# A change to a kernel

A Trainium2 kernel in raw Bass for eight cores. Each change is traced through the code before it is run; then its result is given, and at the end why.

## The inputs

From the reference program:

~~~python
D_MODEL = 1024
BATCH = 16
SEQ = 2048
DEPTH = 1
DEC_BATCH = 16
DEC_SEQ = 64
PAST_LEN = 4096
CHUNK = 64
N_MEM = 256
H_A = 8
DH_A = 64
BAND_CHUNKS = 8
WIN_A = BAND_CHUNKS * CHUNK
REL_CLIP = 128
H_B = 4
DH_B = 64
H_M = 4
DH_M = 128
D_A = H_A * DH_A
D_B = H_B * 2 * DH_B
D_M = H_M * DH_M
N_BRANCH = 3
D_IN = 3 * D_A + 3 * D_B + D_M + N_BRANCH * D_MODEL
D_FF = 2816
CONV_W = 3
Q_BLOCK = 128
EPS = 1e-6
NEG_INF = -1e30
def setup_inputs(seed: int = 0) -> dict:
    key = jax.random.key(seed)
    ks = iter(jax.random.split(key, 40))
    def nrm(shape, scale=1.0):
        return jax.random.normal(next(ks), shape, jnp.float32) * scale
    a_buf = min(WIN_A, PAST_LEN)
    return {
        "x_prompt": nrm((BATCH, SEQ, D_MODEL)),
        "x_sample": nrm((DEC_BATCH, DEC_SEQ, D_MODEL)),
        "mem_prompt": nrm((BATCH, N_MEM, D_MODEL)),
        "cache_a_k": nrm((DEPTH, DEC_BATCH, a_buf, H_A, DH_A)),
        "cache_a_v": nrm((DEPTH, DEC_BATCH, a_buf, H_A, DH_A)),
        "cache_b_k": nrm((DEPTH, DEC_BATCH, PAST_LEN, H_B, 2 * DH_B)),
        "cache_b_v": nrm((DEPTH, DEC_BATCH, PAST_LEN, H_B, 2 * DH_B)),
        "cache_mem_k": nrm((DEPTH, DEC_BATCH, N_MEM, H_M, DH_M)),
        "cache_mem_v": nrm((DEPTH, DEC_BATCH, N_MEM, H_M, DH_M)),
        "state_ffn_conv": nrm((DEPTH, DEC_BATCH, CONV_W - 1, D_FF)),
        "g_mix": 1.0 + nrm((DEPTH, D_MODEL), 0.02),
        "w_in": nrm((DEPTH, D_MODEL, D_IN), D_MODEL ** -0.5),
        "b_gate": nrm((DEPTH, N_BRANCH * D_MODEL), 0.02),
        "rel_bias": nrm((DEPTH, H_A, 2 * REL_CLIP + 1), 0.1),
        "lam_q": nrm((DEPTH, 2, DH_B), 0.1),
        "lam_k": nrm((DEPTH, 2, DH_B), 0.1),
        "g_sub": 1.0 + nrm((DEPTH, 2 * DH_B), 0.02),
        "g_mem": 1.0 + nrm((DEPTH, D_MODEL), 0.02),
        "w_mem_kv": nrm((DEPTH, D_MODEL, 2 * D_M), D_MODEL ** -0.5),
        "w_oa": nrm((DEPTH, D_A, D_MODEL), D_A ** -0.5),
        "w_ob": nrm((DEPTH, D_B, D_MODEL), D_B ** -0.5),
        "w_om": nrm((DEPTH, D_M, D_MODEL), D_M ** -0.5),
        "w_out": nrm((DEPTH, D_MODEL, D_MODEL), D_MODEL ** -0.5),
        "g_ffn": 1.0 + nrm((DEPTH, D_MODEL), 0.02),
        "w_up": nrm((DEPTH, D_MODEL, 2 * D_FF), D_MODEL ** -0.5),
        "w_conv": nrm((DEPTH, CONV_W, D_FF), CONV_W ** -0.5),
        "b_conv": nrm((DEPTH, D_FF), 0.02),
        "w_down": nrm((DEPTH, D_FF, D_MODEL), D_FF ** -0.5),
        "g_final": 1.0 + nrm((D_MODEL,), 0.02),
    }
~~~

## The kernel

This version passes the check below. Parts that the changes do not touch are left out, as marked.

~~~python
import numpy as np
from contextlib import ExitStack
import concourse.bass as bass
import concourse.mybir as mybir
from concourse.bass_utils import run_bass_kernel_spmd
F32 = mybir.dt.float32
BF16 = mybir.dt.bfloat16
AF = mybir.ActivationFunctionType
ALU = mybir.AluOpType
AX = mybir.AxisListType
D = 1024
KD = 8
SEQ = 2048
TS = 512
NSTEP = SEQ // TS
DFF = 2816
NFF = 22
LPAST = 4096
EPS = 1e-6
LAM_INIT = 0.2
# ... lines 21 to 27 stand in the diff
class Signal:
    def __init__(self, handle):
        self.handle = handle
        self.count = 0
class Values:
# ... lines 33 to 43 left out
    def up(self, name, *events):
        s = self.sema(name)
        s.count += 1
        for ev in events:
            self.events[ev] = (name, s.count)
        return s.handle, 1
    def up_dma(self, name, *events):
        s = self.sema(name)
        s.count += 16
        for ev in events:
            self.events[ev] = (name, s.count)
        return s.handle, 16
    def also(self, name, event):
        self.events[event] = (name, self.sema(name).count)
    def has(self, *event):
        return self.known is not None and event in self.known.events
    def number(self, kind, key):
        of = self.numbers.setdefault(kind, {})
        of[key] = len(of)
        return of[key]
    def count(self, kind):
        return len(self.numbers.get(kind, {}))
    def of(self, kind, key):
        return self.numbers[kind][key]
# ... lines 68 to 72 left out
    def wait_ge(self, *event):
        if self.values.known is None:
            return
        name, value = self.values.known.events[event]
        if self.passed.get(name, 0) < value:
            self.passed[name] = value
            self.e.wait_ge(self.values.sema(name).handle, value)
# ... lines 80 to 88 left out
def program(nc, es, v):
    pe, act, dve, pool, sp = [Engine(e, v) for e in (nc.tensor, nc.scalar, nc.vector, nc.gpsimd, nc.sync)]
    def din(name, shape):
        return nc.dram_tensor(name, list(shape), F32, kind="ExternalInput").ap()
    def dout(name, shape):
        return nc.dram_tensor(name, list(shape), F32, kind="ExternalOutput").ap()
# ... lines 95 to 130 left out
    hT = sb("hT", [128, KD, TS], BF16)
# ... lines 132 to 141 left out
    stg = sb("stg", [128, 3, 512], F32)
# ... lines 143 to 147 left out
    psall = es.enter_context(nc.psum_tensor("ps", [128, 8, 512], F32))
    ps = [psall[:, i, :] for i in range(8)]
# ... lines 150 to 153 left out
    SAMPLE = 8
    prompt = lambda n: n < SAMPLE
    ntok = lambda n: TS if prompt(n) else 128
    tiles = lambda n: [(i * 128, 128) for i in range(4)] if prompt(n) else [(0, 64), (64, 64)]
    last_t = lambda n: prompt(n) and n % 4 == 3
# ... lines 159 to 169 left out
    load_no = {key: w for w, key in enumerate(loads)}
# ... lines 171 to 177 left out
    def wview(n, key, c0, K, ncol):
        return ring[:, load_no[(n, key)] % NRING, c0:c0 + K * ncol].rearrange("p (k c) -> p k c", k=K)
# ... lines 180 to 193 left out
    def cast_slot(e, by, w):
        idx = w
        if w >= len(SLOT_KEYS):
            return
        for x, (ix, c0, c1) in enumerate(pieces):
            if ix != idx or cast_by_act(c0) != (by == "a"):
                continue
            e.wait_ge("landed", x)
            if w >= NRING:
                e.wait_ge("slot", w - NRING)
                e.wait_ge("kept", w - NRING)
            dst = ring[:, w % NRING, c0:c1].rearrange("p (a c) -> p a c", c=512)
            if by == "a":
                act.e.activation(out=dst, in_=home(x, c1 - c0), func=AF.Copy).then_inc(*v.up("a_cast", ("cast", x), ("cast_a", idx)))
            else:
                dve.e.tensor_copy(out=dst, in_=home(x, c1 - c0)).then_inc(*v.up("d_cast", ("cast", x), ("cast_d", idx)))
    def s_pieces(idx):
        for x, (ix, c0, c1) in enumerate(pieces):
            if ix == idx:
                if x >= NHOME:
                    sp.wait_ge("cast", x - NHOME)
                sp.e.dma_start(out=home(x, c1 - c0), in_=wslots[idx, :, c0:c1].rearrange("p (a c) -> p a c", c=512)
                               ).then_inc(*v.up_dma("landed%d" % (x % NHOME), ("landed", x)))
    def s_keep(idx):
        c = slot_cols(SLOT_KEYS[idx])
        for by in ("cast_a", "cast_d"):
            sp.wait_ge(by, idx)
        sp.e.dma_start(out=wscr[idx, :, 0:c], in_=ring[:, idx % NRING, 0:c]).then_inc(*v.up_dma("kept%d" % (idx % NRING), ("kept", idx)))
    def begin(key):
        g = v.number("gemm", key)
        if g >= 7:
            pe.wait_ge("free", g - 7)
        return ps[g % 7]
    def all_free():
        g = v.count("gemm")
        for j in range(max(0, g - 7), g):
            pe.wait_ge("free", j)
# ... lines 231 to 237 left out
        kind, n, i = key[0], key[1], key[2]
# ... lines 239 to 243 left out
    def pool_copies(key):
        return staged(key) and key[0] in ("tva", "tvb", "tmv")
    def t_norm(kind, n, i, tsz):
# ... lines 247 to 249 left out
        if w:
            pe.wait_ge("bank7", w - 1)
# ... lines 252 to 262 left out
    def s_ahead(n, i):
        k = ahead_no[(n, i)]
        if k >= 3:
            pn, pi = ahead[k - 3]
            sp.wait_ge("xn", norm_no[("mix", pn, pi)])
        for f in (6, 7):
            sp.wait_ge("m", n - 1, f)
        if k % 3:
            sp.wait_ge("ffn", n - 1, NFF - 1)
        c0, tsz = tiles(n)[i]
        src = xp[n // 4, (n % 4) * TS + c0:(n % 4) * TS + c0 + tsz, :] if prompt(n) else xs[i, :, :]
        sp.e.dma_start(out=x_rows("mix", n, i)[0:tsz, :], in_=src).then_inc(*v.up_dma("ahead%d" % (k % 3), ("xin", "mix", n, i)))
# ... lines 275 to 277 left out
        if kind in ("mix", "mem"):
# ... lines 279 to 291 left out
    def a_hT(kind, n, i, c0, tsz):
        u = norm_no[(kind, n, i)]
        if by_act(i):
            act.wait_ge("tr", u)
            act.e.activation(out=hT[:, :, c0:c0 + tsz], in_=psT.rearrange("p (k c) -> p k c", k=KD)[:, :, 0:tsz],
                             func=AF.Copy).then_inc(*v.up("a_hT", ("hT", u), ("bank7", v.of("bank7", ("norm", u)))))
# ... lines 298 to 306 left out
    def d_hT(kind, n, i, c0, tsz):
        u = norm_no[(kind, n, i)]
        if not by_act(i):
            dve.wait_ge("tr", u)
            dve.e.tensor_copy(out=hT[:, :, c0:c0 + tsz], in_=psT.rearrange("p (k c) -> p k c", k=KD)[:, :, 0:tsz]
                              ).then_inc(*v.up("d_hT", ("hT", u), ("bank7", v.of("bank7", ("norm", u)))))
    def t_wait_hT(kind, n):
        for i in range(4 if kind == "mem" else len(tiles(n))):
            pe.wait_ge("hT", norm_no[(kind, n, i)])
    def a_stage(key, bk, tsz, ncol, dst):
        s = v.of("stg", key)
        if by_act(key[2]):
            act.wait_ge("full", key)
            if s >= 3:
                act.wait_ge("stored", s - 3)
                if v.has("vcopy", s - 3):
                    act.wait_ge("vcopy", s - 3)
            act.e.activation(out=stg[0:tsz, s % 3, 0:ncol], in_=bk[0:tsz, 0:ncol], func=AF.Copy
                             ).then_inc(*v.up("a_stg", ("stg", s), ("ev", key), freed(key)))
        act.wait_ge("stg", s)
        act.e.dma_start(out=dst, in_=stg[0:tsz, s % 3, 0:ncol]).then_inc(*v.up_dma("stored%d" % (s % 3), ("stored", s)))
    def d_stage(key, bk, tsz, ncol):
        s = v.of("stg", key)
        if not by_act(key[2]):
            dve.wait_ge("full", key)
            if s >= 3:
                dve.wait_ge("stored", s - 3)
                if v.has("vcopy", s - 3):
                    dve.wait_ge("vcopy", s - 3)
            dve.e.tensor_copy(out=stg[0:tsz, s % 3, 0:ncol], in_=bk[0:tsz, 0:ncol]
                              ).then_inc(*v.up("d_stg", ("stg", s), ("ev", key), freed(key)))
    def p_copy(key, dst, tsz):
        s = v.of("stg", key)
        pool.wait_ge("stg", s)
        pool.e.tensor_copy(out=dst, in_=stg[0:tsz, s % 3, :].rearrange("p (h d) -> p h d", h=dst.shape[1])).then_inc(*v.up("p_vcopy", ("vcopy", s), ("vrow", key)))
    def t_fm(key, wv, c0, K, rhs, ncols, kpart=128):
# ... lines 343 to 346 left out
    def t_tm(key, lhs, tsz, wv, ncol, K, waits=None):
        bk = begin(key)
        for k in range(K):
            if waits is not None:
# ... lines 351 to 353 left out
    def t_slot(n, key):
        w = load_no[(n, key)]
        if w < len(SLOT_KEYS):
            pe.wait_ge("cast_a", w)
            pe.wait_ge("cast_d", w)
        else:
            pe.wait_ge("ring", w)
    def t_slot_done(n, key):
        v.also("pe_gemm", ("slot", load_no[(n, key)]))
    def t_mem():
# ... lines 364 to 367 left out
        wv = wview(("mem", 0), ("mem", 0), 0, KD, 512)
# ... lines 369 to 375 left out
        wv = wview(("mem", 0), ("mem", 1), 0, KD, 512)
# ... lines 377 to 380 left out
    def a_mem():
# ... lines 382 to 385 left out
        for c in (0, 2):
            act.wait_ge("full", ("mk", 0, c))
            act.e.activation(out=mkT[:, c, :], in_=bank(("mk", 0, c))[:, :], func=AF.Copy
                             ).then_inc(*v.up("a_ev", ("ev", ("mk", 0, c)), freed(("mk", 0, c))))
        for kind, out in (("tmk", pm_k), ("tmv", pm_v)):
# ... lines 391 to 394 left out
    def d_mem():
# ... lines 396 to 398 left out
        cast_slot(dve, "d", 2)
        for c in (1, 3):
            dve.wait_ge("full", ("mk", 0, c))
            dve.e.tensor_copy(out=mkT[:, c, :], in_=bank(("mk", 0, c))[:, :]
                              ).then_inc(*v.up("d_ev", ("ev", ("mk", 0, c)), freed(("mk", 0, c))))
        for kind in ("tmk", "tmv"):
            if kind == "tmv":
                cast_slot(dve, "d", 3)
            for i in range(4):
                d_stage((kind, 0, i), bank((kind, 0, i)), 128, 512)
    def p_mem():
        for i in range(4):
            pool.e.dma_start(out=xt[:, i, :], in_=memp[i // 2, (i % 2) * 128:(i % 2 + 1) * 128, :]
                             ).then_inc(*v.up_dma("xin%d" % i, ("xin", "mem", 0, i)))
        pool.wait_ge("xn", norm_no[("mem", 0, 3)])
        pool.e.dma_start(out=gb[:, 2, :], in_=g4[3, :, :]).then_inc(*v.up_dma("gain2", ("gain", "fin", 0)))
# ... lines 415 to 418 left out
    def p_load_x(n, i):
        c0, tsz = tiles(n)[i]
        src = xp[n // 4, (n % 4) * TS + c0:(n % 4) * TS + c0 + tsz, :] if prompt(n) else xs[i, :, :]
# ... lines 422 to 425 left out
        pool.e.dma_start(out=xt[0:tsz, i, :], in_=src).then_inc(*v.up_dma("xin%d" % i, ("xres", n, i), *([("xin", "mix", 0, i)] if n == 0 else [])))
    def fm_dst(kind, n, c):
        if kind == "ka":
            return kaT[:, c, (n % 2) * TS:(n % 2) * TS + TS] if prompt(n) else kaT[:, c, 0:128]
        if kind == "kb":
            return kbT[:, c, (n % 4) * TS:(n % 4 + 1) * TS] if prompt(n) else kbT[:, c, 0:128]
        return U[:, {"qa": 0, "qb": 4, "qm": 8}[kind] + c, 0:ntok(n)]
    def tm_dram(kind, n, i):
        if not prompt(n):
            return {"tka": sa_k, "tva": sa_v}[kind][i, 448:512, :] if kind in ("tka", "tva") else {"tkb": sb_k, "tvb": sb_v}[kind][i, :, :]
        b, r = n // 4, (n % 4) * TS + i * 128
        if kind in ("tka", "tva"):
            return {"tka": pa_k, "tva": pa_v}[kind][b, i * 128:(i + 1) * 128, :]
# ... lines 439 to 445 stand in the diff
        return out
    def t_proj(n):
        t_wait_hT("mix", n)
        for kind, g, fm, tm in proj_parts(n):
            t_slot(n, ("in", g))
            wv = wview(n, ("in", g), 0, KD, 512)
            if fm:
                for c in range(4):
                    t_fm((kind, n, c), wv, c * 128, KD, lambda k: hT[:, k, 0:ntok(n)], ntok(n))
            if tm:
                for i, (c0, tsz) in enumerate(tiles(n)):
                    key = ("t" + kind, n, i)
                    if staged(key):
                        v.number("stg", key)
                    t_tm(key, lambda k: hT[:, k, c0:c0 + tsz], tsz, wv, 512, KD)
            t_slot_done(n, ("in", g))
    def a_proj(n):
        for kind, g, fm, tm in proj_parts(n):
            if n == 0:
                cast_slot(act, "a", load_no[(0, ("in", g))] + 2)
            if fm:
                for c in (0, 2):
                    act.wait_ge("full", (kind, n, c))
                    act.e.activation(out=fm_dst(kind, n, c), in_=bank((kind, n, c))[:, 0:ntok(n)], func=AF.Copy
                                     ).then_inc(*v.up("a_ev", ("ev", (kind, n, c)), freed((kind, n, c))))
            if tm:
                for i, (c0, tsz) in enumerate(tiles(n)):
                    key = ("t" + kind, n, i)
                    if staged(key):
                        a_stage(key, bank(key), tsz, 512, tm_dram("t" + kind, n, i))
                    elif by_act(i):
                        act.wait_ge("full", key)
                        act.e.activation(out=va[:, (4 * n + i) % 8, :, 0:64], in_=bank(key).rearrange("p (h d) -> p h d", h=8), func=AF.Copy
                                         ).then_inc(*v.up("a_ev", ("vrow", key), freed(key)))
    def d_proj(n):
        for kind, g, fm, tm in proj_parts(n):
            if n == 0:
                cast_slot(dve, "d", load_no[(0, ("in", g))] + 2)
            if fm:
                for c in (1, 3):
                    dve.wait_ge("full", (kind, n, c))
                    dve.e.tensor_copy(out=fm_dst(kind, n, c), in_=bank((kind, n, c))[:, 0:ntok(n)]
                                      ).then_inc(*v.up("d_ev", ("ev", (kind, n, c)), freed((kind, n, c))))
            if tm:
                for i, (c0, tsz) in enumerate(tiles(n)):
# ... lines 491 to 493 left out
                    elif not by_act(i):
                        dve.wait_ge("full", key)
                        dve.e.tensor_copy(out=va[:, (4 * n + i) % 8, :, 0:64], in_=bank(key).rearrange("p (h d) -> p h d", h=8)
                                          ).then_inc(*v.up("d_ev", ("vrow", key), freed(key)))
    def p_proj(n):
        if n == 1:
            pool.wait_ge("cast", len(pieces) - 1)
# ... lines 501 to 513 stand in the diff
    def items(n):
        t, out = n % 4, []
        for h in range(4):
            out.append(("M", h, 0, 0, 0, TS, h, True, True))
        for h in range(4):
            ks = [(4 * t + j, 128 * j) for j in range(4)] + [(kt, 0) for kt in range(4 * t)]
            for x, (kt, q0) in enumerate(ks):
                out.append(("B", h, kt, 0, q0, TS, 4 + h, x == 0, x == len(ks) - 1))
        for c in range(4):
            js = [j for j in (4, 5, 6, 7, 3, 2, 1, 0) if 4 * t - 4 + j >= 0]
            for x, j in enumerate(js):
                q0, q1 = (0, 128 * (j + 1)) if j <= 3 else (128 * (j - 4), TS)
                out.append(("A", c, 4 * t - 4 + j, j, q0, q1, 8 + c, x == 0, x == len(js) - 1))
        return out
    UNITS = [("M", h) for h in range(4)] + [("B", h) for h in range(4)] + [("A", c) for c in range(4)]
    def ends(its):
        return {it[6]: i for i, it in enumerate(its) if it[8]}
    def at(its, i, late):
        return [u for u, last in ends(its).items() if last + (late if isinstance(late, int) else late[UNITS[u][0]]) == i]
    TURN = {"A": 2, "B": 5, "M": 2}
    EMPTY = {"A": 3, "B": 6, "M": 3}
    def diag(it, n):
        return it[0] == "B" and it[2] >= 4 * (n % 4)
    def o_block(kind, i, x):
        if kind == "A":
            return i // 2, (i % 2) * 130 + x * 65
        if kind == "M":
            return i // 2, (i % 2) * 129
        return (2 * i + x) // 3, ((2 * i + x) % 3) * 129
# ... lines 543 to 548 stand in the diff
        if i >= 2:
            pe.wait_ge("exp", n, i - 2)
        if kind == "M":
            pe.wait_ge("ev", ("qm", n, h))
            for x in range(2):
                m = pe.e.matmul(ps[s + x][:, 0:TS], lhsT=mkT[:, h, (2 * (n // 4) + x) * 128:(2 * (n // 4) + x + 1) * 128], rhs=U[:, 8 + h, :], start=True, stop=True)
# ... lines 555 to 560 stand in the diff
                m = pe.e.matmul(ps[s + x][:, q0:q1], lhsT=kT, rhs=U[r, h + (0 if kind == "A" else 4), q0:q1], start=True, stop=True)
        m.then_inc(*v.up("pe_qk", ("qk", n, i)))
    def t_pv(n, its, i, opened):
        kind, h, kt, j, q0, q1, u, first, last = its[i]
        w = v.number("pT", (n, i))
        if first:
            for b in range(O_BANKS[kind]):
# ... lines 568 to 573 stand in the diff
                b, c0 = o_block(kind, qt, x)
                vv = {"A": lambda: va[:, kt % 8, 2 * h + x, 0:65], "B": lambda: vb[:, kt, h, 0:129], "M": lambda: mv[:, 2 * (n // 4) + x, h, 0:129]}[kind]()
                fresh = (u, b) not in opened
                opened.add((u, b))
                m = pe.e.matmul(o_bank(n, u, b)[:, c0:c0 + vv.shape[1]], lhsT=pT[:, w % 4, x, qt * 128:(qt + 1) * 128], rhs=vv,
                                start=fresh, stop=last, skip_group_check=True)
        m.then_inc(*v.up("pe_pv", ("pv", n, i), ("pfree", w), *([("o", n, u)] if last else [])))
    def t_turn(n, u):
        w = v.number("bank7", ("ot", n, u))
        pe.wait_ge("onorm", n, u)
        pe.wait_ge("bank7", w - 1)
        for i in range(4):
            m = pe.e.transpose(out=psT[:, i * 128:(i + 1) * 128], in_=onorm[:, u % 2, i, :], identity=ident[:, :])
        m.then_inc(*v.up("pe_turn", ("turn", n, u)))
    def t_attn(n):
        its = items(n)
        if n == 0:
            pe.wait_ge("setup_d")
            pe.wait_ge("setup_p")
# ... lines 593 to 604 stand in the diff
        for i in range(len(its) + 6):
            if i < len(its):
# ... lines 607 to 612 stand in the diff
        for g in range(v.count("obank") - 3, v.count("obank")):
            pe.wait_ge("ofree", g)
    def a_exp(n, its, i):
        kind, h, kt, j, q0, q1, u, first, last = its[i]
        w, s = v.of("pT", (n, i)), 2 * (i % 2)
        act.wait_ge("qk", n, i)
        if w >= 4:
# ... lines 620 to 622 left out
        own = [("p", n, i)] if kind == "M" or kind == "B" and not diag(its[i], n) else []
# ... lines 624 to 627 left out
        o = kt - 4 * (n % 4) + 12
        if h == 0 and q0 < 256:
            act.e.activation(out=p(q0, 256), in_=sc(q0, 256), func=AF.Exp, bias=biasB0[:, 0, o:o + 1], scale=0.125)
        c0, bias = (max(q0, 256), biasB0[:, 1, o:o + 1]) if h == 0 else (q0, biasB[:, h, o:o + 1])
        act.e.activation(out=p(c0, TS), in_=sc(c0, TS), func=AF.Exp, bias=bias, scale=0.125
# ... lines 633 to 638 stand in the diff
            for u in at(its, i, 4):
                if UNITS[u][0] == "B":
                    r = ssb[:, u % 2, :]
                    act.wait_ge("ssq_b", n, u)
                    act.e.activation(out=r, in_=r, func=AF.Ln, bias=EPS, scale=1.0 / 128.0).then_inc(*v.up("a_sq", ("lnsq_b", n, u)))
                    act.wait_ge("lnsq_b", n, u)
                    act.e.activation(out=r, in_=r, func=AF.Exp, scale=-0.5).then_inc(*v.up("a_sq", ("rsub", n, u)))
    def d_mask(n, its, i):
        kind, h, kt, j, q0, q1, u, first, last = its[i]
        p = pT[:, v.of("pT", (n, i)) % 4, :, :]
# ... lines 649 to 653 left out
        elif kind == "A" and j >= 3:
# ... lines 655 to 658 left out
    def d_norm(n, u):
        kind, h = UNITS[u]
        slot = u % 2
        dve.wait_ge("o", n, u)
        if n or u >= 2:
            dve.wait_ge("turn", *((n, u - 2) if u >= 2 else (n - 1, u + 10)))
        first = [v.of("obank", (n, u, b)) for b in range(O_BANKS[kind])]
        if kind != "B":
            wd, ch = (65, 2) if kind == "A" else (129, 1)
            for b in range(2):
                blk = o_bank(n, u, b)[:, 0:2 * ch * wd].rearrange("p (e d) -> p e d", d=wd)
                z = zr[:, slot, b * 2 * ch:(b + 1) * 2 * ch]
                dve.e.reciprocal(out=z, in_=blk[:, :, wd - 1]).then_inc(*v.up("d_z", ("rz", n, u, b)))
                dve.wait_ge("rz", n, u, b)
                dve.e.tensor_tensor(out=onorm[:, slot, 2 * b:2 * b + 2, :].rearrange("p i (x d) -> p (i x) d", d=wd - 1), in0=blk[:, :, 0:wd - 1],
                                    in1=z.rearrange("p (e o) -> p e o", o=1).broadcast_to([128, 2 * ch, wd - 1]), op=ALU.mult
                                    ).then_inc(*v.up("d_on", ("ofree", first[b]), *([("onorm", n, u)] if b else [])))
            return
        d = wk[:, 3 + slot, :].rearrange("p (i d) -> p i d", i=4)
        blk = lambda i, x: o_bank(n, u, o_block("B", i, x)[0])[:, o_block("B", i, x)[1]:o_block("B", i, x)[1] + 129]
        for b in range(3):
            e = 2 if b == 2 else 3
            z = o_bank(n, u, b)[:, 0:e * 129].rearrange("p (e d) -> p e d", d=129)[:, :, 128]
            dve.e.reciprocal(out=zr[:, slot, 3 * b:3 * b + e], in_=z).then_inc(*v.up("d_z", ("rz", n, u, b)))
        dve.wait_ge("rz", n, u, 2)
        dve.e.tensor_scalar(out=zl[:, slot, :], in0=zr[:, slot, :].rearrange("p (i x) -> p i x", x=2)[:, :, 1], scalar1=nlam[:, 0:1], scalar2=None, op0=ALU.mult
                            ).then_inc(*v.up("d_z", ("zl", n, u)))
        for i in range(4):
            dve.e.tensor_scalar(out=d[:, i, :], in0=blk(i, 0)[:, 0:128], scalar1=zr[:, slot, 2 * i:2 * i + 1], scalar2=None, op0=ALU.mult
                                ).then_inc(*v.up("d_sub", ("o0", n, u, i)))
        dve.wait_ge("zl", n, u)
        for i in range(4):
            dve.wait_ge("o0", n, u, i)
            more = {0: [("ofree", first[0])], 2: [("ofree", first[1])], 3: [("ofree", first[2]), ("diff", n, u)]}.get(i, [])
            dve.e.scalar_tensor_tensor(out=d[:, i, :], in0=blk(i, 1)[:, 0:128], scalar=zl[:, slot, i:i + 1], in1=d[:, i, :],
# ... lines 694 to 698 left out
    def d_sub_b(n, u):
        d = wk[:, 3 + u % 2, :].rearrange("p (i d) -> p i d", i=4)
        dve.wait_ge("rsub", n, u)
        dve.wait_ge("ssq_b", n, u)
        for i in range(4):
            m = dve.e.scalar_tensor_tensor(out=onorm[:, u % 2, i, :], in0=d[:, i, :], scalar=ssb[:, u % 2, i:i + 1], in1=gsubr[:, :],
                                           op0=ALU.mult, op1=ALU.mult)
# ... lines 706 to 711 stand in the diff
            if i < len(its):
# ... lines 713 to 718 stand in the diff
            for u in at(its, i, 4):
                if UNITS[u][0] == "B":
                    d_sub_b(n, u)
            for u in at(its, i, EMPTY):
                dve.wait_ge("turn", n, u)
                dst = (omT, obT, oaT)[u // 4][:, u % 4, :]
                dve.e.tensor_copy(out=dst, in_=psT[:, 0:512]).then_inc(*v.up("d_oT", ("oT", n, u), ("bank7", v.of("bank7", ("ot", n, u)))))
# ... lines 726 to 731 stand in the diff
                pool.e.memset(pT[0:64, v.of("pT", (n, i)) % 4, :, cc:cc + 64], 0.0).then_inc(*v.up("p_mask", ("p", n, i)))
            if kind == "B" and last:
                d = wk[:, 3 + u % 2, :]
                if u > 4:
                    pool.wait_ge("ssq_b", n, u - 1)
                pool.wait_ge("diff", n, u)
                pool.e.tensor_tensor(out=wk[:, 5, :], in0=d, in1=d, op=ALU.mult).then_inc(*v.up("p_sq", ("sq_b", n, u)))
    def items_sm(bb):
        return [("M", h, 0, mt, 0, 64, h, mt == 0, mt == 1) for h in range(4) for mt in range(2)]
# ... lines 741 to 747 left out
    def t_qk_m(its, i, tag, qc):
        kind, h, m, mt, q0, q1, u, first, last = its[i]
        if i >= 3:
            pe.wait_ge("exp", tag, i - 3)
        pe.e.matmul(ps[4 + i % 3][:, 0:q1], lhsT=mkT[:, h, mt * 128:(mt + 1) * 128], rhs=U[:, 8 + h, qc:qc + q1], start=True, stop=True
                    ).then_inc(*v.up("pe_qk", ("qk", tag, i)))
    def t_pv_m(its, i, tag):
        kind, h, m, mt, q0, q1, u, first, last = its[i]
        w = v.number("pT", (tag, i))
        bo, bz = ps[2 * (u % 2)], ps[2 * (u % 2) + 1]
        pe.wait_ge("p", tag, i)
        if first and u >= 2:
            pe.wait_ge("on", tag, u - 2)
        pe.e.matmul(bo[:, 0:q1], lhsT=mv[:, mt, h, 0:128], rhs=pT[:, w % 4, 0, 0:q1], start=first, stop=last, skip_group_check=True)
        pe.e.matmul(bz[:, 0:q1], lhsT=ones[:, :], rhs=pT[:, w % 4, 0, 0:q1], start=first, stop=last, skip_group_check=True
                    ).then_inc(*v.up("pe_pv", ("pv", tag, i), ("pfree", w), *([("oz", tag, u)] if last else [])))
    def t_sq(tag, h, ncols):
        w = v.number("bank7", ("sq", tag, h))
        pe.wait_ge("sq", tag, h)
        pe.wait_ge("bank7", w - 1)
        pe.e.matmul(ps[7][:, 0:ncols], lhsT=onesf[:, :], rhs=wk[:, 5, 0:ncols], start=True, stop=True
                    ).then_inc(*v.up("pe_sq", ("sqsum", tag, h)))
    def a_exp_m(its, i, tag):
        w = v.of("pT", (tag, i))
        act.wait_ge("qk", tag, i)
        act.wait_ge("pfree", w - 4)
        act.e.activation(out=pT[:, w % 4, 0, 0:64], in_=ps[4 + i % 3][:, 0:64], func=AF.Exp, scale=float(128 ** -0.5)
                         ).then_inc(*v.up("a_exp", ("exp", tag, i), ("p", tag, i)))
    def a_recip(tag, u, M, ncols, ahead):
# ... lines 777 to 783 left out
    def a_sub(tag, h, ncols, ahead):
# ... lines 785 to 788 left out
        act.e.activation(out=wk[:, 5, 0:ncols], in_=ps[7][:, 0:ncols], func=AF.Ln, bias=EPS, scale=1.0 / 128.0
                         ).then_inc(*v.up("a_sq", ("sqln", tag, h), ("bank7", v.of("bank7", ("sq", tag, h)))))
# ... lines 791 to 807 left out
    def t_ktr(x):
        w, q = v.number("bank7", ("k", x)), k_no[x]
        pe.wait_ge("kin", q)
        pe.wait_ge("bank7", w - 1)
# ... lines 812 to 819 left out
    def k_ready(e, x):
        bb, kind, j = x
        q = k_no[x]
        e.wait_ge("ktr", q)
        if kind == "M":
            if bb:
                e.wait_ge("qk", ("sm", 0), 7)
            else:
                e.wait_ge("qk", 7, len(items(7)) - 1)
        elif q >= 2 and KSEQ[q - 2][1] != "M":
            e.wait_ge("kuse", q - 2)
    def a_kT(x):
        if by_act(k_no[x]):
            k_ready(act, x)
            dst, src = k_dst(x)
            act.e.activation(out=dst, in_=src, func=AF.Copy
                             ).then_inc(*v.up("a_kT", ("kT", k_no[x]), ("bank7", v.of("bank7", ("k", x)))))
    def d_kT(x):
        if not by_act(k_no[x]):
            k_ready(dve, x)
            dst, src = k_dst(x)
            dve.e.tensor_copy(out=dst, in_=src).then_inc(*v.up("d_kT", ("kT", k_no[x]), ("bank7", v.of("bank7", ("k", x)))))
    def p_kin(x):
        bb, kind, j = x
# ... lines 844 to 847 left out
        pool.e.dma_start(out=ktile[:, q % 2, :], in_=src).then_inc(*v.up_dma("kin%d" % (q % 2), ("kin", q)))
        if kind == "M":
            if bb and j == 0:
                pool.wait_ge("pv", ("sm", 0), 7)
            elif j == 0:
                pool.wait_ge("pv", 7, len(items(7)) - 1)
            pool.e.dma_start(out=mv[:, j, :, 0:128], in_=cmv[bb, j * 128:(j + 1) * 128, :].rearrange("p (h d) -> p h d", h=4)).then_inc(*v.up_dma("mvin%d" % j, ("mvin", bb, j)))
# ... lines 855 to 859 left out
        pool.e.dma_start(out=vtile[:, q % 2, :], in_=src).then_inc(*v.up_dma("vin%d" % (q % 2), ("vin", q)))
    def t_sA(bb):
        qc = bb * 64
        if bb == 0:
            all_free()
            for kind in ("ka", "kb", "qa", "qb", "qm"):
                for c in range(4):
                    pe.wait_ge("ev", (kind, SAMPLE, c))
            for kind in ("tva", "tvb"):
                for i in range(2):
                    pe.wait_ge("vrow", (kind, SAMPLE, i))
# ... lines 871 to 873 left out
        for j in range(5):
# ... lines 875 to 879 left out
            for par in range(2):
# ... lines 881 to 883 left out
                elif bb == 0:
                    pe.wait_ge("exp", 7, len(items(7)) - 1)
# ... lines 886 to 905 left out
    def a_sA(bb):
# ... lines 907 to 922 left out
        act.e.activation(out=wk[:, 0, :], in_=ps[1][:, 0:512], func=AF.Ln).then_inc(*v.up("a_rz", ("slnz", "A", bb)))
# ... lines 924 to 990 left out
    def a_sB(bb):
# ... lines 992 to 1007 left out
        act.e.activation(out=wk[:, 0, :], in_=ps[1][:, 0:512], func=AF.Ln).then_inc(*v.up("a_rz", ("slnz", "B", bb)))
# ... lines 1009 to 1012 left out
    def d_sB(bb):
# ... lines 1014 to 1027 left out
        dve.e.tensor_tensor(out=wk[:, 2, :], in0=ps[0][:, 0:512], in1=wk[:, 0, :], op=ALU.mult).then_inc(*v.up("d_on", ("son", "B", bb)))
# ... lines 1029 to 1031 left out
    def t_sM(bb):
        its, tag = items_sm(bb), ("sm", bb)
        for mt in range(2):
            t_ktr((bb, "M", mt))
            pe.wait_ge("kT", k_no[(bb, "M", mt)])
# ... lines 1037 to 1046 left out
        its, tag = items_sm(bb), ("sm", bb)
# ... lines 1048 to 1053 left out
    def d_sM(bb):
        its, tag = items_sm(bb), ("sm", bb)
        for mt in range(2):
            d_kT((bb, "M", mt))
        for i, it, done in with_finish(its):
            for d in done:
                u = d[6]
                dve.wait_ge("rz", tag, u)
                dve.e.tensor_tensor(out=omT[:, u, bb * 64:bb * 64 + 64], in0=ps[2 * (u % 2)][:, 0:64], in1=wk[:, u % 2, 0:64],
# ... lines 1063 to 1066 left out
    def t_merge(n):
        c = ntok(n)
        if not prompt(n):
            pe.wait_ge("exp", ("sm", 1), 7)
        for f in range(8):
            key = ("mg", f)
            t_slot(n, key)
            if f == 0 and prompt(n):
                for u in range(12):
                    pe.wait_ge("oT", n, u)
            elif f == 0:
# ... lines 1078 to 1080 left out
            t_fm(("oa", n, f), wview(n, key, 0, 4, 128), 0, 4, lambda k: oaT[:, k, 0:c], c)
            t_fm(("ob", n, f), wview(n, key, 512, 4, 128), 0, 4, lambda k: obT[:, k, 0:c], c)
            t_fm(("om", n, f), wview(n, key, 1024, 4, 128), 0, 4, lambda k: omT[:, k, 0:c], c)
            for bb in range(3):
                t_fm(("gt", n, f, bb), wview(n, key, 1536, KD, 384), bb * 128, KD, lambda k: hT[:, k, 0:c], c)
            t_slot_done(n, key)
        so = [wview(n, ("out", cg), 0, KD, 512) for cg in range(2)]
        for cg in range(2):
            t_slot(n, ("out", cg))
        for i, (c0, tsz) in enumerate(tiles(n)):
            for cg in range(2):
                t_tm(("out", n, i, cg), lambda k: U[:, k, c0:c0 + tsz], tsz, so[cg], 512, KD, waits=lambda k: ("m", n, k))
            if i >= 2:
                t_norm("ffn", n, i - 2, tsz)
        for cg in range(2):
# ... lines 1096 to 1101 stand in the diff
            for bb in range(3):
                key = ("gt", n, f, bb)
                act.wait_ge("full", key)
                if f >= 2:
                    act.wait_ge("m", n, f - 2)
                elif prompt(n):
                    act.wait_ge("onorm", n, 7)
                else:
                    act.wait_ge("on", ("sm", 1), 3)
                act.e.activation(out=wk[:, (f % 2) * 3 + bb, 0:c], in_=bank(key)[:, 0:c], func=AF.Sigmoid,
# ... lines 1112 to 1117 stand in the diff
            for bb, kind in enumerate(("oa", "ob", "om")):
                key = (kind, n, f)
                g = wk[:, (f % 2) * 3 + bb, 0:c]
                dve.wait_ge("gate", n, f, bb)
                dve.wait_ge("full", key)
                dve.e.tensor_tensor(out=g, in0=bank(key)[:, 0:c], in1=g, op=ALU.mult).then_inc(*v.up("d_gate", ("gmul", n, f, bb), freed(key)))
        if n == 0:
            cast_slot(dve, "d", load_no[(0, ("up", 0))])
# ... lines 1126 to 1135 left out
        if n == 0:
            cast_slot(dve, "d", load_no[(0, ("up", 1))])
        if prompt(n):
# ... lines 1139 to 1151 left out
    def segs(n):
        return [(0, TS, 0)] if prompt(n) else [(0, 64, 0), (64, 64, 1)]
    def t_up(n, keys, c0, c1):
        for kind, cc in keys:
            key = (kind, n, cc)
            t_slot(n, ("up", cc // 2))
            if c0 == 0:
                begin(key)
            wv = wview(n, ("up", cc // 2), 0 if kind == "ua" else 2048, KD, 256)
            for k in range(KD):
                m = pe.e.matmul(bank(key)[:, c0:c1], lhsT=wv[:, k, (cc % 2) * 128:(cc % 2 + 1) * 128], rhs=hT[:, k, c0:c1],
                                start=(k == 0), stop=(k == KD - 1), skip_group_check=True)
# ... lines 1164 to 1167 left out
    def t_ffn(n):
        c = ntok(n)
        groups = [(kind, cc) for cc in range(NFF) for kind in ("ua", "ug")]
        if prompt(n):
            for i in range(2):
                pe.wait_ge("hT", norm_no[("ffn", n, i)])
# ... lines 1174 to 1195 left out
        for cg in range(2):
            for part, (k0, k1) in enumerate(DN_K):
                t_slot(n, ("dn", cg, part))
                wv = wview(n, ("dn", cg, part), 0, k1 - k0, 512)
# ... lines 1200 to 1214 left out
    def a_ffn(n):
# ... lines 1216 to 1242 left out
        if last_t(n) or not prompt(n):
            for _, _, hb in segs(n):
# ... lines 1245 to 1247 left out
                act.wait_ge("stored", s - 3)
                if v.has("vcopy", s - 3):
                    act.wait_ge("vcopy", s - 3)
                act.e.activation(out=stg[0:NFF, s % 3, 0:256], in_=bank(key)[0:NFF, 0:256], func=AF.Copy
                                 ).then_inc(*v.up("a_stg", ("stg", s), freed(key)))
                act.wait_ge("stg", s)
                dst = (pconv[n // 4] if prompt(n) else sconv[hb]).rearrange("j (c p) -> c j p", p=128)
                act.e.dma_start(out=dst, in_=stg[0:NFF, s % 3, 0:256].rearrange("c (j p) -> c j p", j=2)
                                ).then_inc(*v.up_dma("stored%d" % (s % 3), ("stored", s)))
# ... lines 1257 to 1335 left out
    def a_fin(n):
        for i, (c0, tsz) in enumerate(tiles(n)):
            a_stats("fin", n, i, tsz)
            act.wait_ge("yfin", n, i)
            dst = y_p[n // 4, (n % 4) * TS + c0:(n % 4) * TS + c0 + tsz, :] if prompt(n) else y_s[i, :, :]
            act.e.dma_start(out=dst, in_=xt[0:tsz, i, :]).then_inc(*v.up_dma("stored_y%d" % i, ("stored_y", n, i)))
# ... lines 1342 to 1353 left out
    def s_setup():
        sp.e.dma_start(out=gb[:, 2, :], in_=g4[1, :, :]).then_inc(*v.up_dma("gainm", ("gain", "mem", 0)))
        s_pieces(0)
        sp.e.dma_start(out=gb[:, 0, :], in_=g4[0, :, :]).then_inc(*v.up_dma("gain0", ("gain", "mix", 0)))
        for name, dst, src in (("identf", identf, ident_d[:, :]), ("rbfar", rbfar, rbfar_d[:, :]), ("bg", bg, bgT[:, :]),
# ... lines 1359 to 1363 left out
            sp.e.dma_start(out=out, in_=src).then_inc(*v.up_dma("const", ("const",)))
        sp.e.dma_start(out=rel, in_=relT_d[:, :, :]).then_inc(*v.up_dma("rel", ("rel",)))
        sp.e.dma_start(out=gb[:, 1, :], in_=g4[2, :, :]).then_inc(*v.up_dma("gain1", ("gain", "ffn", 0)))
    def p_setup():
        pool.e.dma_start(out=ident[:], in_=ident_d[:, :]).then_inc(*v.up_dma("ident", ("ident",)))
# ... lines 1369 to 1473 left out
    def gpsimd_program():
        p_setup()
        for n in range(9):
            if prompt(n) and n % 4 == 0:
# ... lines 1478 to 1484 left out
            if prompt(n):
# ... lines 1486 to 1491 left out
    def sync_program():
        s_setup()
        for w, (n, key) in enumerate(loads):
# ... lines 1495 to 1500 left out
            else:
                if w < len(SLOT_KEYS) + 2:
                    s_keep(w - 2)
                if w < len(SLOT_KEYS) + NRING:
                    sp.wait_ge("kept", w - NRING)
                sp.wait_ge("slot", w - NRING)
                sp.wait_ge("kept", idx)
                sp.e.dma_start(out=ring[:, w % NRING, 0:c], in_=wscr[idx, :, 0:c]).then_inc(*v.up_dma("ring%d" % (w % NRING), ("ring", w)))
# ... lines 1509 to 1516 left out
                    s_ahead(n + 1, 3)
            if (n, key) == (8, ("in", 5)):
                for i in range(2):
                    sp.e.dma_start(out=sa_k[i, 0:448, :], in_=cak[i, 64:512, :]).then_inc(*v.up_dma("stored_c", ("stored_c",)))
                    sp.e.dma_start(out=sa_v[i, 0:448, :], in_=cav[i, 64:512, :]).then_inc(*v.up_dma("stored_c", ("stored_c",)))
# ... lines 1522 to 1529 stand in the diff
    tensor_program()
    scalar_program()
    vector_program()
    gpsimd_program()
    sync_program()
_CACHE = {}
def lay_slots(w_in, w_mem, w_oa, w_ob, w_om, w_out, w_up, w_down):
    def cols(W, c0, c1, k0=0, k1=None):
        W = np.asarray(W, dtype=np.float32)
        W = W[k0 * 128:W.shape[0] if k1 is None else k1 * 128, c0:c1]
        return W.reshape(-1, 128, c1 - c0).transpose(1, 0, 2)
    out = np.zeros((len(SLOT_KEYS), 128, RING_COLS), dtype=np.float32)
    for idx, key in enumerate(SLOT_KEYS):
        kind, i = key[:2]
        if kind in ("mem", "in", "out"):
            parts = [cols({"mem": w_mem, "in": w_in, "out": w_out}[kind], i * 512, (i + 1) * 512)]
        elif kind == "mg":
            parts = [cols(W, i * 128, (i + 1) * 128) for W in (w_oa, w_ob, w_om)]
            parts.append(np.concatenate([cols(w_in, c0, c0 + 128) for c0 in (3584 + i * 128, 4608 + i * 128, 5632 + i * 128)], axis=2))
        elif kind == "up":
# ... lines 1550 to 1606 left out
~~~

## The check

Each version is built for the chip and then run in the instruction-level simulator with its race detector on. The run must end, and the outputs must be finite and agree with the reference within bounds. A version can fail by a data race, a semaphore race, a deadlock, NaN or inf, wrong values, a read of memory that it has not written, or a refusal by the build. The simulator fills memory that was never written with NaN and refuses most reads of bytes that still belong to an earlier tile.

## Change 1, to the kernel above

~~~diff
--- before.py
+++ after.py
@@ -21,7 +21,7 @@
 NRING = 3
 RING_COLS = 4608
 DN_K = ((0, 8), (8, 16), (16, 22))
-PROJ = (("ka", 1), ("va", 2), ("qa", 0), ("kb", 4), ("vb", 5), ("qm", 6), ("qb", 3))
+PROJ = (("kb", 4), ("vb", 5), ("qm", 6), ("qb", 3), ("ka", 1), ("va", 2), ("qa", 0))
 SLOT_KEYS = [("mem", 0), ("mem", 1)] + [("in", g) for _, g in PROJ] + [("mg", f) for f in range(8)] + [("out", 0), ("out", 1)] \
     + [("up", c) for c in range(NFF // 2)] + [("dn", cg, part) for cg in range(2) for part in range(3)]
 SLOPES = [2.0 ** (-8.0 * (h + 1) / 4.0) for h in range(4)]
@@ -439,7 +439,7 @@
         return {"tkb": pb_k, "tvb": pb_v}[kind][b, r:r + 128, :]
     def proj_parts(n):
         out = []
-        for kind, g in PROJ:
+        for kind, g in PROJ[:4] if prompt(n) else PROJ:
             fm = kind in ("ka", "kb", "qa", "qb", "qm")
             tm = kind in ("kb", "va", "vb") or (kind == "ka" and (last_t(n) or not prompt(n)))
             out.append((kind, g, fm, tm))
@@ -501,13 +501,11 @@
             pool.wait_ge("cast", len(pieces) - 2)
             pool.e.memset(va[:, 4:8, :, 64:65], 1.0)
             pool.e.memset(vb[:, 4:16, :, 128:129], 1.0).then_inc(*v.up("p_set", ("ones_again",)))
-        for kind in ("va", "vb"):
+        for kind in ("vb",) if prompt(n) else ("vb", "va"):
             for i, (c0, tsz) in enumerate(tiles(n)):
                 key = ("t" + kind, n, i)
-                if not pool_copies(key):
-                    continue
                 if prompt(n):
-                    dst = va[:, (4 * n + i) % 8, :, 0:64] if kind == "va" else vb[:, (4 * n + i) % 16, :, 0:128]
+                    dst = vb[:, (4 * n + i) % 16, :, 0:128]
                 else:
                     dst = va[0:64, i, :, 0:64] if kind == "va" else vb[0:64, i, :, 0:128]
                 p_copy(key, dst, tsz)
@@ -543,6 +541,54 @@
     O_BANKS = {"A": 2, "B": 3, "M": 2}
     def o_bank(n, u, b):
         return ps[4 + v.of("obank", (n, u, b)) % 3]
+    def late(n):
+        rows = [("tka", i) for i in range(4)] if last_t(n) else []
+        return [("ka", c) for c in range(4)] + rows + [("tva", i) for i in range(4)] + [("qa", c) for c in range(4)]
+    def late_span(n, i):
+        first, count, total = 4, 16 * (n % 4 + 1) - 3, KD * len(late(n))
+        p = i - first
+        return range(p * total // count, (p + 1) * total // count) if 0 <= p < count else range(0)
+    def late_done(n, i):
+        return [late(n)[x // KD] for x in late_span(n, i) if x % KD == KD - 1]
+    def t_late(n, i):
+        for x in late_span(n, i):
+            kind, j = late(n)[x // KD]
+            k = x % KD
+            key = ("in", {"ka": 1, "tka": 1, "tva": 2, "qa": 0}[kind])
+            wv = wview(n, key, 0, KD, 512)
+            if k == 0:
+                t_slot(n, key)
+                w = v.number("bank7", (kind, n, j))
+                pe.wait_ge("bank7", w - 1)
+            if kind in ("ka", "qa"):
+                m = pe.e.matmul(ps[7][:, :], lhsT=wv[:, k, j * 128:(j + 1) * 128], rhs=hT[:, k, :], start=(k == 0), stop=(k == KD - 1))
+            else:
+                m = pe.e.matmul(ps[7][:, :], lhsT=hT[:, k, j * 128:(j + 1) * 128], rhs=wv[:, k, :], start=(k == 0), stop=(k == KD - 1))
+            if k == KD - 1:
+                if last_t(n) and kind in ("tka", "tva"):
+                    v.number("stg", (kind, n, j))
+                m.then_inc(*v.up("pe_late", ("late", kind, n, j)))
+                if (kind, j) in (("tva", 3), ("qa", 3), ("tka" if last_t(n) else "ka", 3)):
+                    v.also("pe_late", ("slot", load_no[(n, key)]))
+    def d_late(n, kind, j):
+        dve.wait_ge("late", kind, n, j)
+        free = ("bank7", v.of("bank7", (kind, n, j)))
+        if last_t(n) and kind in ("tka", "tva"):
+            st = v.of("stg", (kind, n, j))
+            dve.wait_ge("stored", st - 3)
+            if v.has("vcopy", st - 3):
+                dve.wait_ge("vcopy", st - 3)
+            dve.e.tensor_copy(out=stg[:, st % 3, :], in_=ps[7][:, :]).then_inc(*v.up("d_stg", ("stg", st), *([free] if kind == "tka" else [])))
+        if kind == "tva":
+            dve.e.tensor_copy(out=va[:, (4 * n + j) % 8, :, 0:64], in_=ps[7].rearrange("p (h d) -> p h d", h=8)
+                              ).then_inc(*v.up("d_late", ("vrow", (kind, n, j)), free))
+        elif kind in ("ka", "qa"):
+            dve.e.tensor_copy(out=fm_dst(kind, n, j), in_=ps[7][:, :]).then_inc(*v.up("d_late", ("ev", (kind, n, j)), free))
+    def p_late(n, kind, j):
+        if last_t(n) and kind in ("tka", "tva"):
+            st = v.of("stg", (kind, n, j))
+            pool.wait_ge("stg", st)
+            pool.e.dma_start(out=tm_dram(kind, n, j), in_=stg[:, st % 3, :]).then_inc(*v.up_dma("late_out%d" % (st % 3), ("stored", st)))
     def t_qk(n, its, i):
         kind, h, kt, j, q0, q1, u, first, last = its[i]
         s = 2 * (i % 2)
@@ -555,6 +601,8 @@
         else:
             if first:
                 pe.wait_ge("ev", ("qa" if kind == "A" else "qb", n, h))
+                if kind == "A":
+                    pe.wait_ge("ev", ("ka", n, h))
             for x in range(2):
                 r = slice(64 * x, 64 * x + 64)
                 kT = kaT[r, h, (kt % 8) * 128:(kt % 8) * 128 + 128] if kind == "A" else kbT[r, h, kt * 128:(kt + 1) * 128]
@@ -568,6 +616,9 @@
                 g = v.number("obank", (n, u, b))
                 if g >= 3:
                     pe.wait_ge("ofree", g - 3)
+            if kind == "A":
+                for r in range(4):
+                    pe.wait_ge("vrow", ("tva", n, r))
         pe.wait_ge("p", n, i)
         for x in range(2):
             for qt in range(q0 // 128, q1 // 128):
@@ -593,12 +644,9 @@
         elif n == 1:
             pe.wait_ge("ones_again")
         all_free()
-        for kind in ("ka", "kb"):
-            for c in range(4):
-                pe.wait_ge("ev", (kind, n, c))
-        for kind in ("tva", "tvb"):
-            for i in range(4):
-                pe.wait_ge("vrow", (kind, n, i))
+        for i in range(4):
+            pe.wait_ge("ev", ("kb", n, i))
+            pe.wait_ge("vrow", ("tvb", n, i))
         opened = set()
         t_qk(n, its, 0)
         t_qk(n, its, 1)
@@ -607,6 +655,7 @@
                 if i + 2 < len(its):
                     t_qk(n, its, i + 2)
                 t_pv(n, its, i, opened)
+            t_late(n, i)
             for u in at(its, i, TURN):
                 t_turn(n, u)
         pe.wait_ge("exp", n, len(its) - 1)
@@ -633,6 +682,8 @@
                          ).then_inc(*v.up("a_exp", ("exp", n, i), *own))
     def a_attn(n):
         its = items(n)
+        if n == 0:
+            cast_slot(act, "a", load_no[(0, ("in", 0))])
         for i in range(len(its) + 5):
             if i < len(its):
                 a_exp(n, its, i)
@@ -706,6 +757,8 @@
         m.then_inc(*v.up("d_on", ("onorm", n, u)))
     def d_attn(n):
         its = items(n)
+        if n == 0:
+            cast_slot(dve, "d", load_no[(0, ("in", 0))])
         if n:
             dve.wait_ge("ffn", n - 1, NFF - 1)
         for i in range(len(its) + 7):
@@ -713,6 +766,9 @@
                 d_mask(n, its, i)
             for u in at(its, i, 1):
                 d_norm(n, u)
+            if i:
+                for kind, j in late_done(n, i - 1):
+                    d_late(n, kind, j)
             for u in at(its, i, 2):
                 if UNITS[u][0] == "B":
                     d_ssq_b(n, u)
@@ -726,6 +782,8 @@
     def p_attn(n):
         its = items(n)
         for i, (kind, h, kt, j, q0, q1, u, first, last) in enumerate(its):
+            for what, r in late_done(n, i):
+                p_late(n, what, r)
             if kind == "A" and j < 3:
                 cc = 64 * (2 * j + 1)
                 pool.wait_ge("exp", n, i)
@@ -1096,6 +1154,9 @@
             t_slot_done(n, ("out", cg))
     def a_merge(n):
         c = ntok(n)
+        if n == 0:
+            for w in range(2):
+                cast_slot(act, "a", load_no[(0, ("mg", w))])
         for f in range(8):
             if n == 0:
                 cast_slot(act, "a", load_no[(0, ("mg", f))] + 2)
@@ -1112,6 +1173,9 @@
                                  bias=bg[:, bb * 8 + f:bb * 8 + f + 1]).then_inc(*v.up("a_gate", ("gate", n, f, bb), freed(key)))
     def d_merge(n):
         c = ntok(n)
+        if n == 0:
+            for w in range(2):
+                cast_slot(dve, "d", load_no[(0, ("mg", w))])
         for f in range(8):
             if n == 0:
                 cast_slot(dve, "d", load_no[(0, ("mg", f))] + 2)
@@ -1522,8 +1586,8 @@
             if (n, key) == (8, ("in", 1)):
                 sp.wait_ge("full", ("cs", 7, 0))
                 sp.e.dma_start(out=ahist[:, :, :, :], in_=sconvT[:, :, :, :]).then_inc(*v.up_dma("hist_in", ("hist_in",)))
-        for s in range(3):
-            sp.wait_ge("stored", max(x for x in range(v.count("stg")) if x % 3 == s))
+        for s in range(v.count("stg")):
+            sp.wait_ge("stored", s)
         for i in range(4):
             sp.wait_ge("stored_y", 8 if i < 2 else 7, i)
         sp.wait_ge("stored_c")
~~~

### Trace

1. Hunks in order.
- `PROJ` is reordered: kb, vb, qm, qb, then ka, va, qa. This changes `SLOT_KEYS`, `loads` and the ring slots.
- `proj_parts` keeps only the first four entries for a prompt step.
- `p_proj` copies only vb for a prompt and drops the `pool_copies` test.
- New functions `late`, `late_span`, `late_done`, `t_late`, `d_late`, `p_late` use PSUM bank 7, `hT`, ring slots, `stg`, `kaT`, `va`, `U`, and the semaphores `pe_late`, `d_late`, `late_out%d`.
- `t_qk` waits for `("ka", n, h)`, and `t_pv` waits for the four tva rows.
- Of ka, kb, tva and tvb, `t_attn` waits only for kb and tvb at entry, and calls `t_late(n, i)` before `t_turn`.
- `a_attn` and `d_attn` cast slot in-0 at n = 0; `d_attn` calls `d_late` for i - 1; `p_attn` calls `p_late`.
- `a_merge` and `d_merge` cast mg 0 and mg 1 at n = 0.
- The final sync loop waits for every staged number.

2. Load numbering: mem 0 and 1 are w = 0, 1; in 4, 5, 6, 3 are w = 2 to 5; in 1, 2, 0 are w = 6, 7, 8; mg 0 is w = 9. Is every slot cast once? `d_mem` casts 2 and 3. The four projection parts cast `load_no + 2` = 4, 5, 6, 7. The attention head casts 8. The merge head casts 9 and 10, then f = 0 casts 11. The sequence has no hole on DVE, and the new ACT calls match it. Slots 6, 7, 8 occupy ring positions 0, 1, 2 during attention, and w = 9 waits for `("slot", 6)`, which `v.also("pe_late", ...)` records.

3. Could `hT` be overwritten while late groups still read it? The next writer, `a_hT` or `d_hT`, waits for `tr`, raised by PE transposes that come after the late matmuls in the PE stream. The Trainium skill's TensorE page states that matmuls start and complete in program order, so that read is covered.

4. `p_proj` without the `pool_copies` test: for a prompt it takes tvb rows. The bodies of `staged` and the test for tvb are partly left out. `t_attn` waits for `("vrow", ("tvb", n, i))`, and `p_copy` produces that name. Nothing printed contradicts it.

5. The late spans for n = 0. `late(0)` holds 4 ka, 4 tva and 4 qa entries, since `last_t(0)` is false: 12 groups. `total` is 8 * 12 = 96, and `count` is 16 * 1 - 3 = 13. At i = 4, p = 0 gives `range(0, 96 // 13)` = range(0, 7). At i = 5, p = 1 gives range(7, 14). At i = 16, p = 12 gives range(88, 96). `items(0)` has 4 M, 16 B and 16 A entries, so the A items begin at i = 20, after the last late trip. Spans are therefore not multiples of 8, and a group can be left open across the end of a trip.

6. At i = 4, `t_late(0, 4)` handles x = 0 to 6. At x = 0, k = 0: `w = v.number("bank7", (kind, n, j))` gives ka 0 its bank-7 number, call it W. The wait is for W - 1, the turn of unit 1, which occurred at i = 3. Seven matmuls with k = 0 to 6 are issued. The one with k = 7, which alone carries `v.up("pe_late", ("late", ...))`, belongs to i = 5.

7. Does anything on PE use bank 7 between those two trips? In `t_attn`, right after `t_late(n, i)`, stands `for u in at(its, i, TURN): t_turn(n, u)`. M unit u has its only item at i = u, so `last` is 0, 1, 2, 3. `TURN["M"]` is 2, so turns happen at i = 2, 3, 4, 5. At i = 4 the unit is u = 2.

8. `t_turn(0, 2)` runs `w = v.number("bank7", ("ot", n, u))`, which is W + 1, as numbers come from `len(of)` in PE code order. It then executes `pe.wait_ge("bank7", w - 1)`, that is, a wait for `("bank7", W)`. Who produces `("bank7", W)`? Only `d_late(0, "ka", 0)`, through `free = ("bank7", v.of("bank7", (kind, n, j)))` on the copy into `fm_dst`; that is count 1 of semaphore `d_late`.

9. `d_late` begins with `dve.wait_ge("late", kind, n, j)`, which needs the k = 7 matmul. `late_done(0, 4)` is empty (no x in 0..6 equals 7 modulo 8); `late_done(0, 5)` contains ka 0, so DVE reaches it in its trip i = 6. The k = 7 matmul stands on PE after `t_turn(0, 2)`, in trip 5. PE waits for DVE's copy, and DVE's copy waits for a matmul behind PE's wait.

10. Can the wait be skipped? Once `values.known` is set, `Engine.wait_ge` omits a wait only where `passed` for the same semaphore already holds the value. The name is `d_late`, the value 1, and PE has waited on no event of `d_late` before this point. The late waits of `t_qk` and `t_pv` for ka and tva come with A items at i = 20 and later in the loop. So the wait is emitted. No other instruction increments `d_late` before ka 0's copy: its producers are the `d_late` calls, in late order.

11. Is another engine able to break the cycle? PE executes its queue in program order, and the Trainium skill's reorder window covers only LDWEIGHTS pulled ahead, not a matmul past a semaphore wait. No second PE stream exists. The cycle is closed. Even without the wait, transposes into bank 7 in the middle of the ka 0 accumulation would spoil it, because the skill's PSUM page says a transpose clears the bank's written bits; the block comes first.

12. Remaining places, briefly. The last-step staging at n = 3 and 7 has `tva` copied twice from bank 7, and `free` is attached to the second copy, which follows the first on DVE; the stores on the pool queue wait for `stg`. The final loop waits for each `("stored", s)`, and all staged numbers appear to have a store. The moved sync-side code around lines 1495 to 1516 is left out. Neither the staging nor the final loop is reached before step 8's block, which arises in the first attention step.

13. Weighing: the earlier projection and cast changes show no fault in printed lines. The bank-7 handover inside `t_attn` at n = 0, i = 4 is certain on every schedule, as it depends only on program order and counts 96, 13 and 8. The forecast is that PE stops at the turn of unit 2 and that the remaining engines stall behind it, a deadlock whether the build or the simulator reports it.

Verdict before the run: it deadlocks (chance of passing: 3 in 100).

### Result

The version deadlocked.

~~~text
DeadlockException: Deadlock detected!
simulate(): machine quiescent with 5 timeline(s) still parked — deadlock:
  Core 0: DVE waits for PE, PE waits for DVE.
  Core 0: DVE is stuck at I-27404 (EventSemaphore, just before kernel.py:781): m_pe_turn (Sem119) is 2 and must be >= 3. PE I-521 (Matmult, kernel.py:637) would add 1, but comes 4 instructions after I-517, where PE is stuck; 93 more instructions would add to it.
  Core 0: PE is stuck at I-517 (EventSemaphore, just before kernel.py:637): m_d_late (Sem122) is 0 and must be >= 1. DVE I-27410 (TensorCopy, kernel.py:586) would add 1, but comes 6 instructions after I-27404, where DVE is stuck; 95 more instructions would add to it.
  Core 0: PL is stuck at I-33761 (EventSemaphore, just before kernel.py:796): m_d_sub (Sem124) is 0 and must be >= 8. DVE I-27427 (TensorScalarPtr, kernel.py:738) would add 1, but comes 23 instructions after I-27404, where DVE is stuck; 303 more instructions would add to it.
  Core 0: SP is stuck at I-35930 (EventSemaphore, just before kernel.py:215): m_d_cast (Sem106) is 18 and must be >= 19. DVE I-27660 (TensorCopy, kernel.py:209) would add 1, but comes 256 instructions after I-27404, where DVE is stuck; 61 more instructions would add to it.
  Core 0: ACT is stuck at I-21672 (EventSemaphore, just before kernel.py:681): m_pe_qk (Sem115) is 7 and must be >= 8. PE I-524 (Matmult, kernel.py:609) would add 1, but comes 7 instructions after I-517, where PE is stuck; 660 more instructions would add to it.
~~~

## Trying a fix

Steps 6 to 9 found it: PE I-517 is `t_turn(0, 2)` needing `m_d_late` >= 1, while ka 0's eighth matmul stands behind it; DVE waits for `m_pe_turn` >= 3, that turn. `late_span` must give whole groups, which cures every later turn too.

~~~diff
--- before.py
+++ after.py
@@ -546,7 +546,7 @@
         return [("ka", c) for c in range(4)] + rows + [("tva", i) for i in range(4)] + [("qa", c) for c in range(4)]
     def late_span(n, i):
-        first, count, total = 4, 16 * (n % 4 + 1) - 3, KD * len(late(n))
+        first, count, total = 4, 16 * (n % 4 + 1) - 3, len(late(n))
         p = i - first
-        return range(p * total // count, (p + 1) * total // count) if 0 <= p < count else range(0)
+        return range(KD * (p * total // count), KD * ((p + 1) * total // count)) if 0 <= p < count else range(0)
     def late_done(n, i):
         return [late(n)[x // KD] for x in late_span(n, i) if x % KD == KD - 1]
~~~

Each trip now holds at most one whole group, since 12 groups meet 13 trips and 16 meet 61. PE's order, late then turn, matches DVE's copies one trip later. From i = 4 on, `d_norm` in trip i + 1 needs no turn of trip i, so it cannot block `d_late`. The last trip stays 16 * (n % 4 + 1), before the A items. The risk is a second fault in left-out staging, load or cast lines, first reached now. Chance of passing: 77 in 100.

The patched version passed the check.

The run confirms that whole groups end the deadlock, with no second fault behind it that the check finds; a chip was not tried. The patch cures the fault. It gives up the even spread: a group's eight matmuls now stand in one trip. "`late_span` must give whole groups" is too strong: holding a turn back until the open group ends can break the cycle too, but only if DVE's copies are put in the same order. As they stand, DVE waits for turn 2 in trip 5, before it copies ka 0 in trip 6, so the turn held back would still wait for a copy behind DVE's wait. The later turns share `late_span`, so no other place needs mending.

## Why change 1 failed

A wait must not need work that is queued behind it on the same engine; that rule comes from each engine's program order. Change 1 queued turn 2 between ka 0's seventh and eighth matmul and made it wait for the copy of the finished group. DVE, for its part, waits for turn 2 before it comes to that copy. A chip would hang too, as the Trainium skill's page on debugging hangs lists unsatisfiable waits as a usual cause. In the first kernel the same waits in `t_turn` were harmless, since turns were bank 7's only users within prompt attention.

The trace in hindsight. The forecast before the first run was right, and steps 5 to 8 decided it. Step 9 is false in "DVE reaches it in its trip i = 6": DVE parks in trip 5, where `EMPTY` makes it wait for turn 2. The cycle that step 9 closes through `late` is real all the same, while the message reports the one through turn 2. The seven counts of `m_pe_qk` place PE in trip 4, after the `t_qk` of item 6. Step 10 is right that the wait is emitted; its `i = 20` is an item number, and the `t_qk` of that item stands in PE trip 18, still long after the block. Step 11's second danger, a turn inside an open group, is absent from the patched version, whose trips hold whole groups only; no run showed that danger alone. Step 12's "moved" is false, since no hunk of change 1 touches lines 1495 to 1516. Steps 4 and 12 rested partly on left-out lines, and the passing run bears out that no fault of the check lay there.

To carry over. When a PSUM bank's accumulation groups are split over loop trips, check that no other user of that bank that starts a group, transposes into it or waits for it to be emptied is queued between a group's first and last matmul, and that the draining engine empties the bank in the order in which PE fills it.
